# A change to a kernel

A Trainium2 kernel in raw Bass. Each change is traced through the code before it is run; then its result is given, and at the end why.

## The inputs

From the reference program:

~~~python
D_MODEL = 1024
BATCH = 1
SEQ = 2048
DEPTH = 1
CHUNK = 64
N_MIXERS = 3
PLE_DIM = 256
D_FF = 4 * D_MODEL
NORM_EPS = 1e-6
SSM_GROUP = 16
SSM_GROUPS = D_MODEL // SSM_GROUP
SSM_STATE = 64
DT_MIN = 1e-3
DT_MAX = 1e-1
CONV_WIDTH = 3
FOX_HEAD_DIM = 64
FOX_HEADS = D_MODEL // FOX_HEAD_DIM
Q_BLOCK = 128
N_SSM_LAYERS = len(range(0, DEPTH, N_MIXERS))
N_CONV_LAYERS = len(range(1, DEPTH, N_MIXERS))
N_FOX_LAYERS = len(range(2, DEPTH, N_MIXERS))
D_MIX = D_MODEL
EPS = 1e-6
NEG = -1e30
ATT_HEAD_DIM = 64
D_ATT = D_MIX // 4
ATT_HEADS = D_ATT // ATT_HEAD_DIM
ATT_LEFT_CHUNKS = 8
ATT_BAND = (ATT_LEFT_CHUNKS + 1) * CHUNK
MAX_REL = 128
N_REL = 2 * MAX_REL + 1
D_ML = D_MIX // 2
ML_HEADS = 4
ML_HEAD_DIM = D_ML // ML_HEADS
ML_CONV = 4
D_CONV = D_MIX - D_ATT - D_ML
CONV_WIDTH_2 = 31
IN_SIZES = (D_ATT, D_ATT, D_ATT, D_ATT,
            D_ML, D_ML, D_ML, D_ML, D_ML,
            ML_HEADS, ML_HEADS,
            D_CONV, D_CONV, D_CONV)
def setup_inputs(seed=0):
    out = dict(first_inputs(seed))
    for name, value in second_inputs(seed + 1).items():
        if name != "x":
            out[name + "_2"] = value
    return out
def setup_inputs(seed=0):
    import zlib
    import numpy as np
    out = dict(_drawn_inputs(seed))
    spreads = {}
    factors = {'norm_ple': 2.747, 'ssm_lam_re': 8.0, 'ml_b_i_2': 5.173}
    for name, (base, spread) in spreads.items():
        noise = np.random.default_rng([zlib.crc32(name.encode()), seed]).standard_normal(out[name].shape)
        drawn = base * np.exp(spread * noise) if base else spread * noise
        out[name] = __import__('jax').numpy.asarray(drawn.astype(out[name].dtype))
    for name, factor in factors.items():
        out[name] = (out[name] * factor).astype(out[name].dtype)
    return out
~~~

## The kernel

This version passes the check below. Parts that the changes do not touch are left out, as marked.

~~~python
from contextlib import ExitStack
import concourse.bass as bass
from concourse import mybir
ALU = mybir.AluOpType
ACT = mybir.ActivationFunctionType
AX = mybir.AxisListType
F32 = mybir.dt.float32
F32R = mybir.dt.float32r
P = 128
SEQ = 2048
D = 1024
EPS = 1e-6
# ... lines 13 to 518 left out
NB = 2
TB = SEQ // NB
KD = D // P
F_GROUPS, F_TILES = 8, 4
N_GLU, N_MLP, N_PLE, N_FM, N_TM = 2 * KD, F_GROUPS * 2 * F_TILES, KD + 2, 20, 14
# ... lines 524 to 530 left out
JOB_STAT2 = JOB_MLP + F_GROUPS * (F_TILES + KD)
JOB_PLE = JOB_STAT2 + 1
JOB_STAT3 = JOB_PLE + 2 * KD
JOB_FM = JOB_STAT3 + 2
JOB_GI = JOB_FM + N_FM
# ... lines 536 to 539 left out
N_COPY = N_JOB - JOB_FM
# ... lines 541 to 545 left out
before = lambda j, by_act: sum(b == by_act for b in BY_ACT[:j])
# ... lines 547 to 556 left out
def dense(nc, env, d, ctx):
# ... lines 558 to 560 left out
    X = sb("X", [P, KD, TB])
    x_at = nc.sbuf_base - KD * TB * 4
    Tt = sb("Tt", [P, KD, TB])
    t_at = nc.sbuf_base - KD * TB * 4
    AH, AL = sb("AH", [P, KD, TB], F32R), sb("AL", [P, KD, TB], F32R)
    FH, FL = sb("FH", [P, F_TILES, TB], F32R), sb("FL", [P, F_TILES, TB], F32R)
    SQ0 = nc.alloc_sbuf_tensor_at("SQ0", [P, 2, TB], F32, offset=nc.sbuf_base - 2 * F_TILES * TB * 4)
    WR = [sb(f"WR{i}", [P, TB]) for i in range(2)]
    WH = [sb(f"WH{i}", [P, TB], F32R) for i in range(2)]
    WL = [sb(f"WL{i}", [P, TB], F32R) for i in range(2)]
    SG = [sb(f"SG{i}", [P, 2, TB // 2]) for i in range(2)]
    V = [sb(f"V{i}", [P, 2, TB // 2]) for i in range(2)]
    RB = sb("RB", [P, TB])
    ones = sb("ones_d", [P, P])
    cv_n, cu_n = 2 * TB * 4, -(-2 * (C_TAPS - 1 + TB) * 4 // 32) * 32
    CV = nc.alloc_sbuf_tensor_at("CV", [P, 2, TB], F32, offset=x_at)
    CU = nc.alloc_sbuf_tensor_at("CU", [P, 2, C_TAPS - 1 + TB], F32, offset=x_at + cv_n)
    MX = nc.alloc_sbuf_tensor_at("MX", [P, 2, M_TAPS - 1 + TB], F32, offset=x_at + cv_n + cu_n)
# ... lines 579 to 587 left out
    GH = [FH[:].rearrange("p a b -> p (a b)").rearrange("p (k n) -> p k n", k=KD), None]
# ... lines 589 to 591 left out
    ps4 = [ps(f"ps_job{i}", [P, 2, TB // 2]) for i in range(4)]
    raw_loaded = [sem("raw_loaded0"), sem("raw_loaded1")]
    hi_done, raw_free = sem("w_hi_done"), sem("w_raw_free")
# ... lines 595 to 600 left out
    gsc_done, rr_done, ms_done = sem("gsc_done"), sem("rr_done"), sem("ms_done")
# ... lines 602 to 604 left out
    with nc.Block() as block:
        @block.sync
        def _(sp):
# ... lines 608 to 618 left out
            with sp.Fori(0, NB) as tb:
                tok = sp.snap(tb * TB, min_val=0, max_val=SEQ - TB)
                for n in range(2):
                    for a, name in ((AH, "y_hi"), (AL, "y_lo")):
                        src = d[name][:, :, bass.ds(sp.snap(tok + n * (TB // 2), min_val=0, max_val=SEQ - TB // 2), TB // 2)]
                        sp.dma_start(a[:, :, n * (TB // 2):(n + 1) * (TB // 2)].bitcast(F32),
# ... lines 625 to 627 left out
                sp.dma_start(X[:], d["x_feat"][:, :, bass.ds(tok, TB)].rearrange("k p n -> p k n")).then_inc(ld_x, 16)
# ... lines 629 to 632 left out
                sp.dma_start(Tt[:, 0:2], d["p_feat"][:, :, bass.ds(tok, TB)].rearrange("k p n -> p k n")).then_inc(ld_p, 16)
# ... lines 634 to 649 left out
        def _(act):
# ... lines 651 to 658 left out
            def whi(w2, s):
                hi(w2, s, WH[s][:])
# ... lines 661 to 664 left out
            with act.Fori(0, NB) as tb:
                job0, w0 = tb * N_JOB, tb * (N_TILE // 2)
                def gates(b):
                    for j in range(4):
                        act.wait_ge(job_done, job0 + (1 + j) + 4 * b)
                        if j % 2 == 0:
                            act.wait_ge(mix_done, 16 * tb + 2 * b + (j // 2 + 1))
                            act.activation(SG[j // 2][:], ps4[j][:], ACT.Sigmoid).then_inc(sg_done, 1)
                        whi(w0 + 2 * b + (j // 2 + 1), j % 2)
                def ple_gate(m):
                    act.wait_ge(job_done, job0 + (JOB_PLE + 2 * m + 1))
                    whi(w0 + (TILE_PLE + 4 + m) // 2, m % 2)
                    act.wait_ge(gsc_done, 8 * tb + (m + 3))
                    act.activation(SG[m % 2][:], SG[m % 2][:], ACT.Sigmoid).then_inc(sg_done, 1)
                def squares(n, k, count, gain=None):
                    act.wait_ge(xadd, N_XADD * tb + (2 + count))
# ... lines 681 to 684 left out
                def inverse_rms(job, n, out):
                    act.wait_ge(job_done, job0 + (job + 1))
                    act.activation(SG[0][:], ps4[job % 4][:], ACT.Ln, bias=eps[:]).then_inc(ln_done, 1)
# ... lines 688 to 695 left out
                def last_norms():
                    inverse_rms(JOB_STAT3, 3, SG[1][:])
# ... lines 698 to 718 left out
                def group(fg, last):
                    w1 = w0 + fg * F_TILES + TILE_MLP // 2
                    for f in range(F_TILES):
                        n = 32 * tb + 4 * fg + f
                        act.wait_ge(job_done, job0 + fg * (F_TILES + KD) + (JOB_MLP + f + 1))
                        whi(w1 + (f // 2 + 1), f % 2)
                        act.wait_ge(relu_done, n + 1)
                        act.activation(halves(FH[:, f]), SG[f % 2][:], ACT.Square).then_inc(fh_done, 1)
                    if last:
                        act.wait_ge(fl_done, 32 * tb + (4 * F_GROUPS + 2))
                    for m2 in range(F_TILES):
                        act.wait_ge(job_done, job0 + fg * (F_TILES + KD) + (JOB_MLP + F_TILES + 2 * m2 + 2))
                        whi(w1 + (F_TILES + m2) // 2 + 1, m2 % 2)
# ... lines 732 to 737 left out
                for i in range(2):
                    hi(w0 + (TILE_PLE + 2) // 2, i, FH[:, 2 + i])
# ... lines 740 to 742 left out
                for k in range(2):
                    act.copy(FH[:, k], Tt[:, k]).then_inc(ph_done, 1)
# ... lines 745 to 754 left out
                act.dma_start(d["x2"][:, :, bass.ds(tb * TB, TB)].rearrange("k p n -> p k n"), X[:]).then_inc(st_x, 16)
                tok = bass.ds(tb * TB, TB)
# ... lines 757 to 761 left out
                def take(j):
                    src, fn = ps4[(JOB_FM + j) % 4][:], ACT.Sigmoid if KINDS[j] in ("c_b", "tm_sigmoid") else ACT.Silu
                    if BY_ACT[j]:
                        act.wait_ge(job_done, job0 + (JOB_FM + j + 1))
# ... lines 766 to 772 left out
                def store(j):
# ... lines 774 to 785 left out
                    elif KINDS[j] == "gi":
                        n = j - GI_AT
                        dst, src = d["gi"][:, bass.ds(tb * TB + n * (TB // 2), TB // 2)], v[0:8, 0]
                    else:
                        g = [i for i in range(4) if TM_AT + sum(TM_JOBS[:i]) <= j][-1]
                        n = j - TM_AT - sum(TM_JOBS[:g])
                        per = TB // TM_JOBS[g]
                        dst = d["tm"][bass.ds(tb * TB + n * per, per), sum(TM_COLS[:g]):sum(TM_COLS[:g + 1])]
# ... lines 794 to 796 left out
                for j in range(N_COPY):
                    if j < N_FM:
                        act.wait_ge(job_done, job0 + (JOB_FM + j + 1))
# ... lines 800 to 803 left out
                    for g in range(3):
                        if j == TM_AT + sum(TM_JOBS[:g]):
                            act.wait_ge(job_done, job0 + (JOB_FM + j))
# ... lines 807 to 821 left out
        def _(pool):
# ... lines 823 to 830 left out
            def wlo(w, s):
                lo(w, s, WL[s][:], WH[s][:], WR[s][:])
            for s in range(2):
                wlo(s, s)
            with pool.Fori(0, NB) as tb:
# ... lines 836 to 844 left out
                with pool.Fori(0, F_GROUPS) as fg:
                    w1 = w0 + fg * (2 * F_TILES) + TILE_MLP
                    for f in range(F_TILES):
# ... lines 848 to 850 left out
                        pool.tensor_tensor(halves(FL[:, f]), V[f % 2][:], halves(FH[:, f]).bitcast(F32), ALU.subtract).then_inc(fl_done, 1)
                    for m2 in range(F_TILES):
                        wlo(w1 + (F_TILES + m2 + 2), m2 % 2)
                split(1)
                for i in range(2):
                    lo(w0 + (TILE_PLE + 2 + i), i, FL[:, 2 + i], FH[:, 2 + i], WR[i][:])
                for k in range(2):
                    pool.wait_ge(ph_done, 2 * tb + k + 1)
                    pool.tensor_tensor(FL[:, k], Tt[:, k], FH[:, k].bitcast(F32), ALU.subtract).then_inc(pl_done, 1)
# ... lines 860 to 874 left out
        def _(dve):
            dve.memset(V[0][:, 0, 0:1], 0.0).then_inc(mix_done, 2)
            dve.memset(V[0][:, 0, 1:2], 0.0).then_inc(xadd, 2)
            dve.sem_inc(gsc_done, 2)
# ... lines 879 to 889 left out
            with dve.Fori(0, NB) as tb:
                job0 = tb * N_JOB
                def mix(job, base, m, s):
# ... lines 893 to 897 left out
                    dve.tensor_tensor(V[s][:], ps4[(job + 2 * s + 1) % 4][:], SG[s][:], ALU.mult).then_inc(mix_done, 1)
# ... lines 899 to 901 left out
                def scale_gate(m):
# ... lines 903 to 905 left out
                    dve.tensor_tensor(SG[m % 2][:], ps4[(JOB_PLE + 2 * m) % 4][:], halves(RB[:]), ALU.mult).then_inc(gsc_done, 1)
# ... lines 907 to 914 left out
                def gained(i, count, k):
                    dve.wait_ge(xadd, N_XADD * tb + (2 + count + k + 1))
# ... lines 917 to 920 left out
                def last_norms():
# ... lines 922 to 925 left out
                    dve.wait_ge(job_done, job0 + (JOB_STAT3 + 2))
                    dve.tensor_tensor(V[0][:], ps4[(JOB_STAT3 + 1) % 4][:], V[0][:], ALU.mult).then_inc(ms_done, 1)
# ... lines 928 to 950 left out
                def group(fg, last):
                    for f in range(F_TILES):
                        n = 32 * tb + 4 * fg + f
                        dve.wait_ge(r_done, 4 * tb + 1)
                        dve.wait_ge(job_done, job0 + fg * (F_TILES + KD) + (JOB_MLP + f + 1))
                        dve.wait_ge(fh_done, n + 1)
                        dve.wait_ge(v_done, n + 1)
                        dve.scalar_tensor_tensor(SG[f % 2][:], ps4[(JOB_MLP + f) % 4][:], 0.0, halves(RB[:]),
# ... lines 959 to 964 left out
                    for m in range(KD):
                        dve.wait_ge(job_done, job0 + fg * (F_TILES + KD) + (JOB_MLP + F_TILES + m + 1))
                        xm = halves(X[:, m])
                        dve.tensor_tensor(xm, xm, ps4[(JOB_MLP + F_TILES + m) % 4][:], ALU.add).then_inc(xadd, 1)
# ... lines 969 to 983 left out
                def convolve(j, i):
                    x, out, m0 = MX[:, i % 2], V[j % 2], MC_INC * 8 * tb + MC_INC * i + 1
                    tail = slice(TB, TB + M_TAPS - 1)
                    dve.wait_ge(mc, m0)
                    dve.wait_ge(conv_out, 8 * tb + (i + 1))
                    dve.tensor_copy(halves(x[:, M_TAPS - 1:]), ps4[(JOB_FM + j) % 4][:]).then_inc(copied, 1)
# ... lines 990 to 992 left out
                    for k in range(M_TAPS):
                        xk = halves(x[:, k:k + TB])
# ... lines 995 to 1001 left out
                def add_tap(n):
                    k, t = n // 2, n % 2
                    xk = CU[:, t, k:k + TB]
# ... lines 1005 to 1016 left out
                for j in range(N_COPY):
                    if not BY_ACT[j]:
                        dve.wait_ge(job_done, job0 + (JOB_FM + j + 1))
                    src = ps4[(JOB_FM + j) % 4]
# ... lines 1021 to 1038 left out
                dve.tensor_copy(cu_tail[:], CU[:, :, TB:]).then_inc(cu_free, 1)
        @block.tensor
        def _(pe):
# ... lines 1042 to 1048 left out
            halves_of = [slice(n * (TB // 2), (n + 1) * (TB // 2)) for n in range(2)]
            def two_by_parts(jobs, k_tiles, ah, al, wait, between=None):
                for ks in (range(k_tiles - 1), (k_tiles - 1,)):
                    for q, (slot, wh, wl) in enumerate(jobs):
                        for n, t in enumerate(halves_of):
                            for k in ks:
                                if n == 0 and q == 0:
                                    wait(k)
                                for i, (l, r) in enumerate(((wh(k), ah[:, k, t]), (wh(k), al[:, k, t]), (wl(k), ah[:, k, t]))):
                                    last = pe.matmul(ps4[slot][:, n], l, r, start=(k == 0 and i == 0),
# ... lines 1059 to 1063 left out
            def two_by_passes(jobs, k_tiles, ah, al, wait_hi, wait_lo, between=None):
                for k in range(k_tiles):
                    wait_hi(k)
                    for slot, wh, wl in jobs:
                        for n, t in enumerate(halves_of):
                            pe.matmul(ps4[slot][:, n], wh(k), ah[:, k, t], start=(k == 0), stop=False)
                            pe.matmul(ps4[slot][:, n], wl(k), ah[:, k, t], start=False, stop=False)
                if between:
                    between()
                for k in range(k_tiles):
                    wait_lo(k)
                    for slot, wh, wl in jobs:
                        for n, t in enumerate(halves_of):
                            last = pe.matmul(ps4[slot][:, n], wh(k), al[:, k, t], start=False, stop=(k == k_tiles - 1))
                        if k == k_tiles - 1:
                            last.then_inc(job_done, 1)
            def job(slot, k_tiles, wh, wl, ah, al, wait=None, wait_half=None):
                for n in range(2):
                    if wait_half:
                        wait_half(n)
                    t = slice(n * (TB // 2), (n + 1) * (TB // 2))
                    last = product(ps4[slot][:, n], k_tiles,
                                   lambda k: ((wh(k), ah[:, k, t]), (wh(k), al[:, k, t]), (wl(k), ah[:, k, t])),
                                   wait if n == 0 else None)
                last.then_inc(job_done, 1)
            def tile(s, at=0):
                return (lambda k: WH[s][:, (at + k) * P:(at + k + 1) * P]), (lambda k: WL[s][:, (at + k) * P:(at + k + 1) * P])
            def stat(slot, count, acc=RB[:]):
                pe.wait_ge(acc_done, count)
                for n in range(2):
                    last = pe.matmul(ps4[slot][:, n], ones[:], acc[:, n * (TB // 2):(n + 1) * (TB // 2)], start=True, stop=True)
                last.then_inc(job_done, 1)
            pe.wait_ge(ones_set, 1)
            with pe.Fori(0, NB) as tb:
                w0 = tb * N_TILE
                with pe.Fori(0, N_GLU // 4) as b:
                    pe.wait_ge(copied, N_BY_DVE * tb + 4)
                    pe.wait_ge(gated, N_BY_ACT * tb + 1)
                    for j in range(4):
                        pe.wait_ge(raw_free, w0 + 4 * b + (j + 3))
                        pe.wait_ge(mix_done if j % 2 else sg_done, 16 * tb + 2 * b + (j // 2 + 1))
                        job(j, KD, *tile(j % 2), AH, AL,
                            wait_half=(lambda n: pe.wait_ge(ld_y[n], 32 * tb + 32)) if j == 0 else None)
                def group(fg, first):
                    w1 = w0 + fg * (2 * F_TILES) + TILE_MLP
                    x1 = N_XADD * tb + KD * fg
                    if first:
                        pe.wait_ge(raw_free, w1 + 4)
                        pe.wait_ge(mix_done, 16 * tb + (KD - 1 + 2))
                        pe.wait_ge(sg_done, 16 * tb + (KD + 2))
                        two_by_passes([((JOB_MLP + f) % 4, *tile(f % 2)) for f in range(2)], KD, AH, AL,
                                      lambda k: pe.wait_ge(ah_done, 24 * tb + (k + 1)),
                                      lambda k: pe.wait_ge(al_done, 24 * tb + (k + 1)),
                                      lambda: stat(JOB_STAT1 % 4, 32 * tb + 8))
                    for f in range(2 if first else 0, F_TILES):
                        pe.wait_ge(raw_free, w1 + (f + 3))
                        pe.wait_ge(xadd, x1 + (f + 5 + 2))
                        if (JOB_MLP + f) % 4 == JOB_STAT1 % 4:
                            pe.wait_ge(r_done, 4 * tb + 1)
                        job((JOB_MLP + f) % 4, KD, *tile(f % 2), AH, AL)
                    pe.wait_ge(raw_free, w1 + (F_TILES + 3))
                    pe.wait_ge(relu_done, 32 * tb + 4 * fg + 2)
                    two_by_parts([((JOB_MLP + F_TILES + m) % 4, *tile(0, m * F_TILES)) for m in range(2)], F_TILES, FH, FL,
                                 lambda k: pe.wait_ge(fl_done, 32 * tb + 4 * fg + (k + 1 + 2)))
                    for m in range(2, KD):
                        if m % 2 == 0:
                            pe.wait_ge(raw_free, w1 + (F_TILES + m // 2 + 3))
                        if m < 4:
                            pe.wait_ge(relu_done, 32 * tb + 4 * fg + (m + 1))
                        else:
                            pe.wait_ge(xadd, x1 + (KD + m - 3 + 2))
                        job((JOB_MLP + F_TILES + m) % 4, F_TILES, *tile(m // 2 % 2, m % 2 * F_TILES), FH, FL)
                group(0, True)
                with pe.Fori(1, F_GROUPS) as fg:
                    group(fg, False)
                pe.wait_ge(raw_free, w0 + (TILE_PLE + 4))
                pe.wait_ge(xadd, N_XADD * tb + (2 + KD + KD * F_GROUPS))
                gate01 = [((JOB_PLE + 2 * m) % 4, *tile(m)) for m in range(2)]
                def gate_part(m, ks):
                    slot, wh, wl = gate01[m]
                    for n, t in enumerate(halves_of):
                        for k in ks:
                            if m == 0 and n == 0:
                                pe.wait_ge(al_done, 24 * tb + (8 + k + 1))
                            for i, (l, r) in enumerate(((wh(k), AH[:, k, t]), (wh(k), AL[:, k, t]), (wl(k), AH[:, k, t]))):
                                last = pe.matmul(ps4[slot][:, n], l, r, start=(k == 0 and i == 0), stop=(k == KD - 1 and i == 2))
                    return last
                for m in range(2):
                    gate_part(m, range(KD - 1))
                stat(JOB_STAT2 % 4, 32 * tb + 16)
                for m in range(KD):
                    if m < 2:
                        gate_part(m, (KD - 1,)).then_inc(job_done, 1)
                    else:
                        pe.wait_ge(raw_free, w0 + (TILE_PLE + m + 5))
                        pe.wait_ge(gsc_done, 8 * tb + (m + 1))
                        job((JOB_PLE + 2 * m) % 4, KD, *tile(m % 2), AH, AL)
                    if m == 0:
                        pe.wait_ge(raw_free, w0 + (TILE_PLE + 6))
                        pe.wait_ge(pl_done, 2 * tb + 2)
                    if m == 1:
# ... lines 1165 to 1172 stand in the diff
                        done = before(j - 4, by_act) + 1
                        if by_act:
                            pe.wait_ge(gated, N_BY_ACT * tb + (done + 1))
                        else:
                            pe.wait_ge(copied, N_BY_DVE * tb + (done + 4))
                pe.wait_ge(raw_free, w0 + (TILE_FM + 4))
                two_by_passes([((JOB_FM + j) % 4, *tile(j % 2)) for j in range(2)], KD, AH, AL,
                              lambda k: pe.wait_ge(ah_done, 24 * tb + (16 + k + 1)),
                              lambda k: pe.wait_ge(al_done, 24 * tb + (16 + k + 1)))
                for j in range(2, N_FM):
                    pe.wait_ge(raw_free, w0 + (TILE_FM + j + 3))
                    slot_read(j)
                    job((JOB_FM + j) % 4, KD, *tile(j % 2), AH, AL)
                pe.wait_ge(gl_done, 1)
                for n in range(2):
                    t = slice(n * (TB // 2), (n + 1) * (TB // 2))
                    slot_read(GI_AT + n)
                    product(ps4[(JOB_GI + n) % 4][0:8, 0], KD,
                            lambda k: ((gwh[:, k], AH[:, k, t]), (gwh[:, k], AL[:, k, t]), (gwl[:, k], AH[:, k, t]))
                            ).then_inc(job_done, 1)
                c, tiles = TM_AT, 0
                for g in range(4):
                    n = TM_COLS[g]
                    tiles += n // P
                    pe.wait_ge(raw_free, w0 + (TILE_TM + tiles + 2))
                    per = TB // P // TM_JOBS[g]
                    for j in range(TM_JOBS[g]):
                        slot_read(c)
                        out = ps4[(JOB_FM + c) % 4][:].rearrange("p a b -> p (a b)")
                        for i in range(per):
                            t = slice((j * per + i) * P, (j * per + i + 1) * P)
                            last = product(out[:, i * n:(i + 1) * n], KD,
                                           lambda k: ((AH[:, k, t], GH[g % 2][:, k, 0:n]), (AL[:, k, t], GH[g % 2][:, k, 0:n]),
                                                      (AH[:, k, t], GL[g % 2][:, k, 0:n])))
                        last.then_inc(job_done, 1)
                        c += 1
A_HEADS, A_DIM = 4, 64
A_TILES = A_HEADS * A_DIM // P
QB = 128
N_QB = SEQ // QB
WIN = 512 + QB
KT = WIN // QB
NEG = -1e30
NQ4 = 4
ROWS_AT, ROWS_STEP = 4, 2
QC = SEQ // NQ4
def attention(nc, env, d, ctx):
    sb, ps, sem = tools(nc, ctx)
    ident, eps = env["ident"], env["eps"]
    qk = sb("at_qk", [P, 2 * A_TILES, SEQ])
    z = sb("at_z", [P, A_TILES, SEQ])
    v = sb("at_v", [P, N_QB, A_HEADS * A_DIM])
    bias = sb("at_bias", [P, A_HEADS, WIN])
    gain = sb("at_gain", [P, 2])
    blk = sb("at_blk", [P, P])
    half = sb("at_half", [P, 2])
    sq = sb("at_sq", [P, 2, QC])
    lnv, rr = sb("at_ln", [P, 2, QC]), sb("at_r", [P, 2, QC])
    qs = sb("at_qs", [P, 2, 2, A_TILES, QB])
    sbv = sb("at_sb", [P, 2, WIN])
    e = sb("at_e", [P, 2, WIN])
    pT = sb("at_pT", [P, 2, KT, QB])
    mx, ng, sm, rc = (sb(f"at_{n}", [P, 2]) for n in ("mx", "ng", "sm", "rc"))
    o = sb("at_o", [P, 2, A_HEADS * A_DIM])
    om = sb("at_om", [P, 2, A_TILES, QB])
    s_ps = [ps(f"at_s_ps{i}", [P, 2, 512]) for i in range(2)]
    t_ps = ps("at_t_ps", [P, 2 * 512])
    o_ps = [ps(f"at_o_ps{i}", [P, 512]) for i in range(2)]
    x_ps = o_ps[1][:, 256:512].rearrange("p (t n) -> p t n", n=QB)
    ld_z, ld_v, ld_b, ld_g = (sem(f"at_ld_{n}") for n in ("z", "v", "b", "g"))
    ld_qk = [sem(f"at_ld_qk{k}") for k in range(2 * A_TILES)]
    blk_set, bias_set, g_done = sem("at_blk_set"), sem("at_bias_set"), sem("at_g_done")
    sq_done, ms_done, ln_done, r_done, qk_done = (sem(f"at_{n}_done") for n in ("sq", "ms", "ln", "r", "qk"))
    qs_done, s_done, b_done, n_done, e_done, t_done, p_done, pv_done, rc_done, o_done, x_done, m_done = (
        sem(f"at_{n}_done") for n in ("qs", "s", "b", "neg", "e", "t", "p", "pv", "rc", "o", "x", "m"))
    may_add, ld_cv = sem("at_may_add"), sem("at_ld_cv")
    st = [sem("at_st0"), sem("at_st1")]
    N_NORM = 2 * A_TILES * NQ4
    rows = env["rows"]
    def schedule(engine, stages, extra=None):
# ... lines 1253 to 1566 left out
    S = {n: sem(f"m_{n}_done") for n in names}
# ... lines 1568 to 2022 left out
def layouts2(a):
# ... lines 2024 to 2034 left out
    w2_t = tiles(w2, slice(None)).reshape(KD // 2, 2, P, F_GROUPS, F_TILES * P)
    for fg in range(F_GROUPS):
        parts += [w1_t[fg * F_TILES + f] for f in range(F_TILES)]
# ... lines 2038 to 2104 left out
~~~

## The check

Each version is built for the chip and then run in the instruction-level simulator with its race detector on. The run must end, and the outputs must be finite and agree with the reference within bounds. A version can fail by a data race, a semaphore race, a deadlock, NaN or inf, wrong values, a read of memory that it has not written, or a refusal by the build. The simulator fills memory that was never written with NaN and refuses most reads of bytes that still belong to an earlier tile.

## Change 1, to the kernel above

~~~diff
--- before.py
+++ after.py
@@ -1165,8 +1165,14 @@
                         pe.wait_ge(r_done, 4 * tb + 2)
                     pe.wait_ge(mix_done, 16 * tb + (KD + m + 1))
                     job((JOB_PLE + 2 * m + 1) % 4, 2, ple(FH, m), ple(FL, m), FH, FL)
+                def turn_over(slot, count):
+                    for i in range(count):
+                        pe.matmul(ps4[slot][:, i % 2], FH[:, 2, 0:P], FH[:, i % 2, 0:TB // 2], start=True, stop=True)
+                pe.wait_ge(gsc_done, 8 * tb + (KD + 1))
+                turn_over(JOB_STAT3 % 4, 32)
                 stat(JOB_STAT3 % 4, 32 * tb + 31, RB1)
                 stat((JOB_STAT3 + 1) % 4, 32 * tb + 32, RB2)
+                turn_over(JOB_FM % 4, 36)
                 def slot_read(j):
                     if j >= 4:
                         by_act = BY_ACT[j - 4]
~~~

### Trace

1. The diff in order.
   - It adds `turn_over(slot, count)`: matmuls into `ps4[slot][:, i % 2]`, stationary `FH[:, 2, 0:P]`, moving `FH[:, i % 2, 0:TB // 2]`, `start=True, stop=True`, no increment.
   - It adds PE's `wait_ge(gsc_done, 8 * tb + (KD + 1))`.
   - It adds 32 such matmuls into slot `JOB_STAT3 % 4` before the two stats.
   - It adds 36 into slot `JOB_FM % 4` after them.

2. Slots. `N_GLU` is 16, and one stat job precedes the MLP, which puts JOB_STAT1 at 16 and JOB_MLP at 17. This agrees with `(JOB_MLP + f) % 4 == JOB_STAT1 % 4` meeting a case at f=3 (20 % 4 = 0). From the printed lines, JOB_STAT2 = 17 + 96 = 113, JOB_PLE = 114, JOB_STAT3 = 130, JOB_FM = 132. The first burst goes to slot 2, the stats to slots 2 and 3, the second burst to slot 0. Even if the base were off, the differences 16 and 18 from JOB_PLE fix the relations: STAT3 shares the slot of gate m=6 (12 past JOB_PLE), and FM shares that of gate m=7 (14 past it).

3. Legality. TB is 1024, so each `ps4` tensor holds two halves of 512 fp32, one bank each. The moving operand is 128×512 and the stationary 128×128, both F32R in SBUF. The Trainium skill's PSUM page allows at most one bank per matmul output, and this meets it exactly. Indices 0, 1 and 2 lie inside F_TILES = 4.

4. Does the first burst overwrite gate 6 before it is read? The reader is `scale_gate`, which reads `ps4[(JOB_PLE + 2 * m) % 4]` and increments `gsc_done`. That semaphore starts at 2 by `dve.sem_inc(gsc_done, 2)`, so m=6 ends at 8tb + 9. The new wait is 8tb + 8 + 1 = 9 for tb=0 and 17 for tb=1, exactly m=6. The passing gate wait for m=2 is 3, the value after m=0, so the offset agrees. After this wait slot 2 has no unread data.

5. Can that wait hang? `scale_gate(6)` needs gate job 6, which PE issued earlier in the loop. PE's m=7 trip already waited for m=5 by `8 * tb + (m + 1)` = 8. The DVE step needs nothing that PE issues after the new wait. The target is also within the two blocks' totals (10 and 18). No cycle.

6. Does the second burst overwrite gate 7? Its value arrives at `gsc_done` 10, for which no direct wait stands. Before the burst comes `stat(..., 32 * tb + 32, RB2)`, with `pe.wait_ge(acc_done, count)`. Counts 8, 16, 31, 32 per block make 32 the last accumulation, over the final X. Tile 7 of X needs its mix, which needs the sigmoid of `SG`, and `ple_gate(7)` waits `gsc_done` at 8tb + 10 first. So the read of slot 0 precedes the 32nd increment through semaphores. The accumulation lines themselves are left out; the counts and the printed gate chain carry this.

7. Who writes FH? `act.copy(FH[:, k], Tt[:, k])` fills 0 and 1; `hi(..., FH[:, 2 + i])` fills 2 and 3. PE waited `pl_done` 2tb + 2 and `raw_free` at TILE_PLE + 6 before the PLE products, which read the same pieces. The bytes are written and finite.

8. Who overwrites FH meanwhile? `SQ0` lies at `sbuf_base` minus two F_TILES tensors, which is FH's start: it covers FH[:, 0:2]. Could the last squares use SQ0 and meet the burst? Their buffer choice is left out. PLE products m=0..7 read FH[:, 0:2] until the last product, while X tiles are finished one by one; use of SQ0 for those tiles would already conflict with the products unless deferred. The name and place suit the first norm, before MLP fills FH. Nothing printed shows a write here, but the point is not fully closed.

9. `GH[0]` also views all of FH. PE waits for its tile under `TILE_TM + tiles + 2`, after the 20 FM tiles in the weight stream. After the first two, those FM tiles reuse two W slots only as FM jobs finish. Matmuls complete in program order by the tensor engine page, so FM `job_done` counts follow both bursts. The overwrite is later.

10. Are the results disturbed? `stat` uses `start=True` in both halves of slot 2, and FM job 0 starts with `start=(k == 0)` in slot 0, so both bursts are overwritten. `job_done` counts are unchanged, and the slot-2 reader waits for job_done of the stat, the slot-0 reader for FM's first job.

11. No certain fault is met. The riskiest access is the slot 0 burst over gate 7, closed by the wait on `acc_done` 32tb + 32; next is FH[:, 0:2] against `SQ0`, argued from the PLE products' own reads. The forecast is a pass.

Verdict before the run: it passes the check (chance of passing: 85 in 100).

### Result

The version passed the check. It also gave the right result on a Trainium2 chip.

## Why change 1 passed

A near version failed with a data race:

~~~text
RaceCondition: Single-core race (core 0)
READ(WH0) without proper synchronization with prior op WRITE(WH0) which is Activation instruction #321, but this READ is only synchronized with Activation instructions through #320.
Prior Instruction I-3783 : ACT TensorCopy wait:S[raw_loaded0]>=R[Activation_tmp_3780] out=[dt.float32r@WH0_set:[[1024, 128], [1, 1024]]] in=[dt.float32@WR0_set:[[1024, 128], [1, 1024]]]  update:S[w_hi_done]++1
[cut]
~~~

From that version to this one:

~~~diff
--- before.py
+++ after.py
@@ -1168,5 +1168,6 @@
                 def turn_over(slot, count):
                     for i in range(count):
-                        pe.matmul(ps4[slot][:, i % 2], WH[i % 2][:, 0:P], FH[:, i % F_TILES, 0:TB // 2], start=True, stop=True)
+                        pe.matmul(ps4[slot][:, i % 2], FH[:, 2, 0:P], FH[:, i % 2, 0:TB // 2], start=True, stop=True)
+                pe.wait_ge(gsc_done, 8 * tb + (KD + 1))
                 turn_over(JOB_STAT3 % 4, 32)
                 stat(JOB_STAT3 % 4, 32 * tb + 31, RB1)
~~~

The burst most easily breaks on its SBUF operands. The near version took its stationary from `WH[i % 2][:, 0:P]`. The message shows a READ(WH0), by its operand the burst's (the printed part does not name the reader), against ACT's TensorCopy write of WH0, synchronized with Activation only through #320 while the write is #321. That copy increments `w_hi_done`; PE learns that a weight tile is ready from its `raw_free` waits, and none stands at the burst, so ACT may already be refilling the slot for the coming FM tile.

This version reads only `FH[:, 2, 0:P]` and `FH[:, i % 2, 0:TB // 2]`. Those pieces were waited for at m == 0, by `raw_free` at `TILE_PLE + 6` and `pl_done` at `2 * tb + 2`, before the PLE products that read FH. The next use of those bytes that the printed lines show is the `GH[0]` view, read by the later TM products; its fill is left out.

On the PSUM side, `pe.wait_ge(gsc_done, 8 * tb + (KD + 1))` waits for the DVE read of gate 6, which shares the slot of `JOB_STAT3`. For slot 0 the `acc_done` wait in the second stat comes after gate 7's read. Later matmuls there use `start=True`, so the burst's values are overwritten.

The rule, an ordering for every cross-engine data dependency, comes from the message and the skill pages. The message does not show the `gsc_done` wait to be necessary by itself; that variant is not run.

The trace in hindsight. Steps 4, 6 and 7 decided it: the `gsc_done` target is 9 then 17, the `acc_done` wait covers gate 7, and FH was waited for before the products. Recounted: JOB_STAT2 = 17 + 96 = 113, JOB_PLE 114, JOB_STAT3 130, JOB_FM 132, so slots 2, 3 and 0.

Steps 6, 8 and 9 rested on left-out lines: the accumulation, the buffer of the last squares, and the GH loads. Step 2 rested on an unprinted base, which it checked by differences. The pass settles step 8's doubt for the simulator: no reported write of FH[:, 0:2] met the bursts. The chip run gave the right result.

To carry over. When filler matmuls are added between jobs, check that each SBUF operand is one that PE has already waited for and that no engine refills yet, and that the last reader of the target PSUM slot is waited for.
